# A change to a kernel

A Trainium2 kernel in raw Bass. Each change is traced through the code before it is run; then its result is given, and at the end why.

## The inputs

From the reference program:

~~~python
D_MODEL = 1024
BATCH = 1
SEQ = 256
DEPTH = 1
D_CONV = D_MODEL // 2
D_POOL = D_MODEL // 2
D_SC = D_MODEL // 2
CONV_A_K = 31
SC_K = 3
POOL_WINDOWS = (2, 4, 8, 16)
N_POOL_GROUPS = len(POOL_WINDOWS)
POOL_GROUP_DIM = D_POOL // N_POOL_GROUPS
POOL_OUT_DIM = D_MODEL // N_POOL_GROUPS
MAX_WINDOW = max(POOL_WINDOWS)
N_BRANCH = 3
PROJ_SPLITS = (D_CONV, 2 * D_CONV, 2 * D_CONV + D_POOL, 2 * D_CONV + D_POOL + D_SC,
               2 * D_CONV + D_POOL + 2 * D_SC, 2 * D_CONV + D_POOL + 3 * D_SC)
D_IN_PROJ = 2 * D_CONV + D_POOL + 3 * D_SC + N_BRANCH * D_MODEL
N_MEM = 256
XATTN_HEADS = 4
XATTN_HEAD_DIM = D_MODEL // XATTN_HEADS
MOE_GROUPS = 4
EXPERTS_PER_GROUP = 4
N_EXPERTS = MOE_GROUPS * EXPERTS_PER_GROUP
EXPERT_TOP_K = 2
D_EXPERT = D_MODEL // 4
EPS = 1e-6
GRID_W = 64
ATT_HEADS = 8
ATT_KV_HEADS = 2
ATT_HEAD_DIM = 64
ATT_Q_DIM = ATT_HEADS * ATT_HEAD_DIM
ATT_KV_DIM = ATT_KV_HEADS * ATT_HEAD_DIM
ATT_BLOCK = 128
ROPE_THETA = 10000.0
X_HEADS = 4
def setup_inputs(seed=0):
    out = dict(first_inputs(seed))
    for name, value in second_inputs(seed + 1).items():
        if name != "x":
            out[name + "_2"] = value
    return out
def setup_inputs(seed=0):
    import zlib
    import numpy as np
    out = dict(_drawn_inputs(seed))
    spreads = {}
    factors = {'pool_scale': 3.448,
     'norm_x_g': 8.0,
     'norm_mem_g': 3.503,
     'b_rg': 28.109,
     'b_re': 22.265,
     'q_norm_g_2': 8.0,
     'k_norm_g_2': 6.54,
     'conv_b_2': 3.912,
     'hg_lb_2': 2.778,
     'hg_out_norm_g_2': 3.006}
    for name, (base, spread) in spreads.items():
        noise = np.random.default_rng([zlib.crc32(name.encode()), seed]).standard_normal(out[name].shape)
        drawn = base * np.exp(spread * noise) if base else spread * noise
        out[name] = jnp.asarray(drawn.astype(out[name].dtype))
    for name, factor in factors.items():
        out[name] = (out[name] * factor).astype(out[name].dtype)
    return out
~~~

## The kernel

This version passes the check below. Parts that the changes do not touch are left out, as marked.

~~~python
from contextlib import ExitStack
import numpy as np
import concourse.bass as bass
from concourse import mybir
ALU = mybir.AluOpType
ACT = mybir.ActivationFunctionType
F32 = mybir.dt.float32
F32R = mybir.dt.float32r
BF16 = mybir.dt.bfloat16
I32 = mybir.dt.int32
AX_X = mybir.AxisListType.X
P = 128
T = 256
TT = T // P
D = 1024
DK = D // P
# ... lines 17 to 29 left out
EXPERTS = 16
# ... lines 31 to 33 left out
QH = 8
# ... lines 35 to 44 left out
C_K2 = C_XO1 + 4
C_MOE = C_K2 + 4
C_V2 = C_MOE + 3 * EXPERTS
# ... lines 48 to 82 left out
EXPERT_ORDER = tuple((p, j) for p, j in (
# ... lines 84 to 86 left out
def windows(p):
    return (p,) if p < 3 else (3, 4)
FIRST_PASS = [sum(len(windows(p)) for p, _ in EXPERT_ORDER[:n]) for n in range(EXPERTS + 1)]
def gate_half(n):
    return 2 * C_MOE + (6 * n - 2 if n else 0)
def down_half(n):
    return 2 * C_MOE + (6 * n + 8 if n < EXPERTS - 1 else 6 * n + 4)
MOE_HALVES = {}
for _n, (_p, _j) in enumerate(EXPERT_ORDER):
    for _h in range(4):
        MOE_HALVES[gate_half(_n) + _h] = (_p, 6 * _j + _h)
    for _h in range(2):
        MOE_HALVES[down_half(_n) + _h] = (_p, 6 * _j + 4 + _h)
assert sorted(MOE_HALVES) == list(range(2 * C_MOE, 2 * C_V2))
# ... lines 101 to 116 left out
for _name, _n in (("ident", 128), ("rcnt", 4 * PADW), ("cos", T), ("sin", T), ("rot", 128),
# ... lines 118 to 128 left out
def build(nc, stream, xt_in, memt_in, mem2t_in, small_in, const_in, mask_in, router_in, moe_in, out_t):
    ctx = ExitStack()
    with ctx:
        def sb(name, shape, dt=F32):
            return ctx.enter_context(nc.sbuf_tensor(name, shape, dt))
        def sem(name):
            return ctx.enter_context(nc.semaphore(name))
        psum = ctx.enter_context(nc.psum_tensor("psum", [P, 8, 512], F32))
# ... lines 137 to 141 left out
        sq = sb("sq", [P, DK, T])
        memn = sb("memn", [P, 2, DK, T])
# ... lines 144 to 159 left out
        cols = sb("cols", [P, 2, TT])
        lbt = sb("lbt", [P, 8, 8])
        WORK = 12800
        ACT_AT = 8192
        PAIR = DK * T
        area_at = -(-nc.sbuf_base // 32) * 32
        sb("area", [P, WORK + 4 * PAIR])
        def at(name, start, shape, dt):
            return nc.alloc_sbuf_tensor_at(name, shape, dt, offset=area_at + 4 * start)
        work = at("work", 0, [P, WORK], F32)
        xh, xl = (at(n, WORK + i * PAIR, [P, DK, T], F32R) for i, n in enumerate(("xh", "xl")))
        yh, yl = (at(n, WORK + (2 + i) * PAIR, [P, DK, T], F32R) for i, n in enumerate(("yh", "yl")))
        xpair = at("xpair", WORK, [P, 2 * PAIR], F32)
        ypair = at("ypair", WORK + 2 * PAIR, [P, 2 * PAIR], F32)
# ... lines 174 to 180 stand in the diff
        def f32(ap):
            return ap.bitcast(F32)
        def mc(name, n, i=0):
# ... lines 184 to 188 left out
        ident = cn("ident")
        ones = sb("ones", [P, P])[:]
        class Region:
            def __init__(self, start=0):
                self.at = start
            def __call__(self, *dims):
                n = int(np.prod(dims))
                v = work[:, self.at:self.at + n]
                self.at += n
                assert self.at <= WORK, self.at
# ... lines 199 to 212 left out
        merged = work[:, r.at - 8 * (T + PADW):r.at - 8 * (T + PADW) + DK * T].rearrange("p (a b) -> p a b", a=DK)
# ... lines 214 to 230 left out
        sg = r(2, T)
        hid = r(2, T)
# ... lines 233 to 261 left out
        start = r(4)
        order = r(4)
# ... lines 264 to 269 stand in the diff
        slot_of = nc.alloc_sbuf_tensor_at("slot_of", [P, TT, SLOTS], F32R, offset=sq_at)
        r = Region(0)
# ... lines 272 to 279 left out
        assert r.at <= 9216, r.at
# ... lines 281 to 286 left out
        aqk = memn[:, 0, 0:5, :]
        kdup = memn[:, 0, 5:7, :]
        asq2 = sq[:, 0:5, :]
        aqn = sq[:, 0:5, :]
# ... lines 291 to 295 left out
        assert r.at <= ACT_AT
# ... lines 297 to 308 left out
        router_split = sem("router_split")
# ... lines 310 to 319 left out
        xg_ready = sem("xg_ready")
# ... lines 321 to 323 left out
        sq_folded = sem("sq_folded")
# ... lines 325 to 327 left out
        memn_ready = sem("memn_ready")
# ... lines 329 to 350 left out
        turned = sem("probs_turned")
        copied = sem("probs_copied")
# ... lines 353 to 358 stand in the diff
        route_exp = sem("route_exp")
        counted = sem("counted")
# ... lines 361 to 365 left out
        turn_lo = sem("turn_lo")
# ... lines 367 to 369 left out
        silu_done = sem("silu_done")
        hid_made = sem("hid_made")
        hid_turned = sem("hid_turned")
        hid_hi = sem("hid_hi")
        hid_split = sem("hid_split")
# ... lines 375 to 424 left out
        class Splitter:
# ... lines 426 to 428 left out
            def upto(self, c):
                while self.next <= min(c, HALVES - 1):
                    self.issue(self.next, 0)
                    self.skip_to(self.next + 1)
# ... lines 433 to 438 left out
            return y[:, :, 0, :], y[:, :, 1, :]
        def two(ap):
# ... lines 441 to 446 stand in the diff
            return sum(gather_by_act(x) == gather_by_act(i) for x in range(i + 1))
        def gather_view(i):
# ... lines 449 to 463 left out
        def turn_units(u, heads, group, between):
# ... lines 465 to 467 left out
            return [u + i for i, what in enumerate(seq) if what == "turn"]
# ... lines 469 to 475 left out
        def _(sp):
            group_at = []
            def load(c):
                if c in MOE_HALVES:
# ... lines 480 to 486 left out
                    src = stream[bass.ds(group_at[p] * 24 + (2 * C_MOE + h), 1)].rearrange("a p w -> (a p) w")
# ... lines 488 to 490 left out
            for m in range(2):
                q = slice(4 * m, 4 * m + 4)
# ... lines 493 to 507 left out
        def _(pe):
# ... lines 509 to 519 left out
            def three(out, a_h, a_l, b_h, b_l, start, stop, **kw):
                matmul(out, a_h, b_h, start, False, **kw)
                matmul(out, a_h, b_l, False, False, **kw)
                return matmul(out, a_l, b_h, False, stop, **kw)
            def columns(out, slot, x):
                for k in range(DK):
                    w = slice(k * P, (k + 1) * P)
                    last = three(out, wh[:, slot, w], wl[:, slot, w], x[0][:, k, :], x[1][:, k, :], k == 0, k == DK - 1)
                return last
            def rows(out, slot, x):
                for t in range(TT):
                    for k in range(DK):
                        w = slice(k * P, (k + 1) * P)
                        q = slice(t * P, (t + 1) * P)
                        last = three(out(t), x[0][:, k, q], x[1][:, k, q], wh[:, slot, w], wl[:, slot, w],
# ... lines 535 to 543 left out
            def project_rows(n, x):
                u = units.take()
                free_bank(u)
                for j in range(2):
                    c = 2 * n + j
                    wait_split(c)
                    for t in range(TT):
                        q = slice(t * P, (t + 1) * P)
                        for kk in range(DK // 2):
                            k = j * DK // 2 + kk
                            w = slice(kk * 256, (kk + 1) * 256)
                            last = three(psum[:, u % UNITS, t * 256:(t + 1) * 256], x[0][:, k, q], x[1][:, k, q],
# ... lines 556 to 558 left out
            def project_two(n, x, ready):
                part = two_units(n, x, units.take(2), lambda k: pe.wait_ge(xg_ready, DK * ready + k + 1))
# ... lines 561 to 591 left out
            def stats(k, columns=False):
                if k:
                    pe.wait_ge(std_ready, k)
                for m in range(4):
                    pe.wait_ge(sq_folded, 4 * k + m + 1)
# ... lines 597 to 603 left out
            def attention(base, heads, group, scores, values, between=None):
# ... lines 605 to 609 left out
                def turn(h):
# ... lines 611 to 613 left out
                    for m in range(TT):
                        for t in range(TT):
                            last = nc.tensor.transpose(psum[:, u % UNITS, m * T + t * P:m * T + (t + 1) * P],
                                                       probs[:, (base + h) % 4, t, m * P:(m + 1) * P], ident)
# ... lines 618 to 631 left out
                def rest():
# ... lines 633 to 635 left out
                return early, rest
# ... lines 637 to 650 left out
            xg, yg = (xh, xl), (yh, yl)
            def project_native(n, x, tile_ready=None, midway=None):
                u = units.take()
                free_bank(u)
                for j in range(2):
                    c = 2 * n + j
                    wait_raw(c)
                    for k in range(DK):
                        if tile_ready and j == 0:
                            pe.wait_ge(tile_ready, k + 1)
                        if midway and j == 0 and k == 4:
                            midway()
                        last = matmul(psum[:, u % UNITS, j * T:(j + 1) * T], raw[:, c % RAW, k * P:(k + 1) * P],
                                      x[:, k, :], k == 0, k == DK - 1)
                    last.then_inc(half_done, 1)
            pe.wait_ge(ones_set, 1)
            project_native(C_WIN, xg32, xg_ready, lambda: stats(0))
            project_native(C_WIN + 1, xg32)
# ... lines 669 to 674 left out
            pe.wait_ge(memn_ready, 1)
            for m in range(4):
                project_native(C_K1 + m, memn[:, 0])
# ... lines 678 to 706 left out
            for m in range(4):
                for i, x in enumerate((actT, cy)):
# ... lines 709 to 726 left out
            early, rest = attention(0, 4, 1, cross_scores, cross_values)
            early()
            project(C_Q1 + 3, xg)
# ... lines 730 to 744 stand in the diff
                for m in range(4):
                    if t == 0:
                        pe.wait_ge(sq_folded, 4 * 4 + m + 1)
# ... lines 748 to 757 stand in the diff
            def gather_bank(i):
                if i >= 4:
# ... lines 760 to 764 left out
            def gather(i, ks, s0, n):
                b = gather_bank(i)
                for h, x in enumerate((turn_h, turn_l)):
                    for j, k in enumerate(ks):
                        at = (h * len(ks) + j) * n
                        for t in range(TT):
# ... lines 771 to 779 stand in the diff
            matmul(psum[:, STAT, 4:8], ones, ohg[:, 0, :], True, False)
# ... lines 781 to 789 stand in the diff
                gather(k, (k,), 0, 2 * P)
            project_native(C_K2 + 2, memn[:, 1])
            b = gather_bank(8)
            for t in range(TT):
                matmul(psum[:, b, t * P:(t + 1) * P], dest[:, t:t + 1].to_broadcast([P, P]), ident, True, True)
# ... lines 795 to 804 left out
            project_native(C_K2 + 3, memn[:, 1])
            assert units.n == U_V2, units.n
            def up_and_gate(n):
                p, _ = EXPERT_ORDER[n]
                for h in range(4):
                    c = gate_half(n) + h
                    wait_split(c)
# ... lines 812 to 817 stand in the diff
                            last = three(psum[:, 6 + q % 2, :], slots[:, 0, k, w * P:(w + 1) * P],
# ... lines 819 to 845 stand in the diff
            def scatter(w):
                pe.wait_ge(y_split, max(w + 1, 3))
# ... lines 848 to 854 left out
            pe.wait_ge(gather_act, gather_count(20))
            pe.wait_ge(gather_dve, gather_count(19))
# ... lines 857 to 865 stand in the diff
                pe.wait_ge(zeroed, 2)
                pe.wait_ge(std_ready, k)
                for b in range(4):
                    matmul(psum[:, ACC + b, :], zeros[:], zeros[:, 0:1].to_broadcast([P, 512]), True, True)
            def steps(first_chunk, count, ready, per_pass):
                u0 = units.n
                def down(c0, t, i, final=False):
                    pe.wait_ge(ready, i * 2 + (t + 1))
                    for k in range(2):
                        c = c0 + k
                        pe.wait_ge(rest_sem(c), i * per_pass + lo_count(c))
                        for o in range(DK):
                            w = slice(o * P, (o + 1) * P)
                            last = three(psum[:, ACC + o // 2, (o % 2) * T:(o % 2 + 1) * T],
# ... lines 880 to 904 left out
            project_rows(C_V2, yg)
            pe.wait_ge(x_new, 12)
            stats(5)
            for m in range(1, 4):
                project_rows(C_V2 + m, yg)
# ... lines 910 to 927 left out
            def head_row(heads, h, width):
                return ident[0:heads, h:h + 1].to_broadcast([heads, width])
# ... lines 930 to 981 left out
            early, rest = attention(4, QH, 2, gqa_scores, gqa_values, lambda h: level(h + 1))
# ... lines 983 to 1030 left out
            early, rest = attention(12, 4, 1, cross_scores, cross_values)
# ... lines 1032 to 1044 left out
        def _(act):
            def fn(out, in_, f, **kw):
                return nc.scalar.activation(out, in_, f, **kw)
# ... lines 1048 to 1051 left out
            def square_part(k, m, src, ready=None, base=0):
# ... lines 1053 to 1056 left out
                fn(sq[:, 2 * m:2 * m + 2, :], src[:, 2 * m:2 * m + 2, :], ACT.Square).then_inc(sq_ready, 1)
            def root(k, columns=False):
# ... lines 1059 to 1063 left out
                fn(std[:], psum[:, STAT, 0:T], ACT.Sqrt, scale=1.0 / D, bias=eps[:]).then_inc(std_ready, 1)
            def round_high(c, i):
# ... lines 1066 to 1068 left out
                nc.scalar.copy(wh[:, c % SPLIT, :], raw[:, c % RAW, :]).then_inc(hi_ready, 1)
            high = Splitter(round_high, lambda c: True)
# ... lines 1071 to 1077 left out
            high.upto(4)
            root(0)
            for m in range(4):
                act.wait_ge(xn_made, m + 1)
                nc.scalar.copy(xh[:, 2 * m:2 * m + 2, :], xn[:, 2 * m:2 * m + 2, :]).then_inc(xn_hi, 1)
            high.upto(5)
            act.dma_start(const[:], const_in).then_inc(s_cst, 16)
            act.dma_start(memn[:, 0], memt_in).then_inc(s_mem, 16)
            act.dma_start(memn[:, 1], mem2t_in).then_inc(s_mem2, 16)
# ... lines 1087 to 1089 left out
            fn(agate[:, 0:2, :], agate[:, 0:2, :], ACT.Sigmoid).then_inc(agate_sig, 1)
            def from_unit(n, u, out, f=ACT.Copy):
                after(n)
                act.wait_ge(half_done, 2 * n + 2)
                return fn(out, unit_view(u), f).then_inc(act_free, 1)
# ... lines 1095 to 1107 left out
            squares(1, memn[:, 0])
# ... lines 1109 to 1112 left out
            def split_memory(i, pair):
                act.wait_ge(memn_ready, i + 1)
                for m in range(4):
                    q = slice(2 * m, 2 * m + 2)
                    nc.scalar.copy(pair[:, q, :], memn[:, i, q, :]).then_inc(mem_hi, 1)
            act.wait_ge(half_done, 2 * C_K1)
            split_memory(0, xh)
            act.wait_ge(s_mem2, 16)
            squares(2, memn[:, 1])
# ... lines 1122 to 1126 left out
            for m in range(2):
                act.wait_ge(ln_centered, m + 1)
                fn(asq[:, 2 * m:2 * m + 2, :], aacc[:, 2 * m:2 * m + 2, :], ACT.Square).then_inc(ln_sq, 1)
            from_unit(C_V1 + 1, 29, vm[:, :, 256:512])
            act.wait_ge(ln_var, 1)
            fn(lnstd, psum[:, 5, 0:T], ACT.Sqrt, scale=1.0 / 512, bias=eps[:]).then_inc(ln_std, 1)
            act.wait_ge(ln_normed, 2)
            for c in range(4):
                fn(actT[:, c, :], aacc[:, c, :], ACT.Silu, scale=sm("ln_g", c), bias=sm("ln_b", c)).then_inc(a_act, 1)
            from_unit(C_V1 + 2, 30, vm[:, :, 512:768])
            def divide(hh):
                act.wait_ge(rsum_ready, hh + 1)
                for t in range(TT):
                    last = fn(probs[:, hh % 4, t, :], probs[:, hh % 4, t, :], ACT.Copy, scale=rsum[:, hh, t:t + 1])
                last.then_inc(probs_ready, 1)
            def copy_turned(hh, u):
# ... lines 1143 to 1145 left out
                nc.scalar.copy(probsT[:, hh % 3], unit_view(u)).then_inc(copied, 1)
            def exps(base, heads, scale, turn_units, start, end):
                for h in range(start, end):
# ... lines 1149 to 1152 left out
                    for t in range(TT):
                        last = fn(probs[:, hh % 4, t, :], psum[:, 4 + hh % SB, t * T:(t + 1) * T], ACT.Exp,
# ... lines 1155 to 1174 left out
            fn(lbt[:, 3:5, :], lbt[:, 1:3, :], ACT.Exp).then_inc(lb_exp, 1)
# ... lines 1176 to 1181 left out
            for n in range(C_XO1, C_K2):
                after(n)
                square_part(4, n - C_XO1, xT, x_new, 4)
            act.wait_ge(stats_done, 5)
            fn(cols[:, 0, :], psum[:, STAT, T:T + TT], ACT.Sqrt, scale=1.0 / D, bias=eps[:]).then_inc(std_ready, 1)
# ... lines 1187 to 1194 stand in the diff
                    for h in range(2):
                        nc.scalar.copy(slots[:, 0, 4 * h:4 * h + 4, w * P:(w + 1) * P],
                                       psum[:, (2 * i if p == 3 else 4) + h, :].rearrange("p (o s) -> p o s", o=4)
                                       ).then_inc(y_hi, 1)
            def take_key(m):
                act.wait_ge(half_done, 2 * (C_K2 + m) + 2)
                nc.scalar.copy(kT[:, 2 * m:2 * m + 2, :], unit_view(U_K2 + m)).then_inc(act_free, 1)
            def take_gathered(i):
                act.wait_ge(gathered, i + 1)
                out, got = gather_view(i)
# ... lines 1205 to 1214 stand in the diff
            act.wait_ge(dm_ready, 1)
            fn(ed[:], dm[:], ACT.Exp).then_inc(route_exp, 1)
# ... lines 1217 to 1233 stand in the diff
                    split_memory(1, yh)
            sum_high(3, EXPERTS - 1)
            high.upto(2 * C_V2 + 3)
            def loop_steps(first_chunk, count, step):
                passes = (count - 1) // 2
                last = 2 * (first_chunk + 2 + 3 * (count - 1)) + 3
                assert high.next == 2 * (first_chunk + 2) + 4, (high.next, first_chunk)
# ... lines 1241 to 1244 left out
                high.skip_to(2 * (first_chunk + 2) + 4 + PASS * whole)
                for t in range(2 * whole, count - 1):
                    step(t, 0)
                high.skip_to(2 * (first_chunk + 2 + 3 * (count - 1)) + 4)
            squares(5, xT, x_new, 8)
            after(C_V2)
            root(5)
            after(C_V2 + 1)
            for m in range(4):
                if m == 3:
                    after(C_V2 + 2)
                    after(C_V2 + 3)
# ... lines 1257 to 1261 left out
            for j in range(5):
# ... lines 1263 to 1265 left out
                fn(asq2[:, j, :], aqk[:, j, :], ACT.Square).then_inc(qk_sq, 1)
            after(C_WIN2 + 3)
            def forget_sigmoid(m, unit):
                act.wait_ge(unit_free, freed(unit + 1))
                f, k = ((ff, kf), (fb, kb))[m // 2]
                h = slice(2 * (m % 2), 2 * (m % 2) + 2)
                fn(k[:, h, :], f[:, h, :], ACT.Sigmoid, scale=-1.0)
                fn(f[:, h, :], f[:, h, :], ACT.Sigmoid).then_inc(f_sig, 1)
            act.wait_ge(qk_sum, 1)
            fn(cden[0:10, 0, :], psum[0:10, 4, 0:T], ACT.Sqrt, scale=1.0 / 64, bias=eps[0:10, :]).then_inc(qk_std, 1)
# ... lines 1276 to 1282 left out
            for m in range(2):
                after(C_WIN2 + 7 + m)
                act.wait_ge(unit_free, freed(U_WIN2 + 14 + m + 1))
                fn(qh[:, 2 * m:2 * m + 2, :], qh[:, 2 * m:2 * m + 2, :], ACT.Silu).then_inc(hq_act, 1)
# ... lines 1287 to 1290 left out
            for m in range(2):
                after(C_WIN2 + 11 + m)
                act.wait_ge(unit_free, freed(U_WIN2 + 18 + m + 1))
                fn(hgate[:, 2 * m:2 * m + 2, :], hgate[:, 2 * m:2 * m + 2, :], ACT.Silu).then_inc(hg_act, 1)
            exps(*heads, EARLY, QH)
            for hp in range(2):
                act.wait_ge(unit_free, freed(U_REC + hp + 1))
                fn(sq[:, 2 * hp:2 * hp + 2, :], mix2[:, 4 + 2 * hp:6 + 2 * hp, :], ACT.Square).then_inc(rec_sq, 1)
            act.wait_ge(rec_sum, 1)
            fn(cden[0:4, 0, :], psum[0:4, 4, 0:T], ACT.Sqrt, scale=1.0 / 128, bias=eps[0:4, :]).then_inc(rec_std, 1)
# ... lines 1301 to 1320 left out
            def ffn_centre(f, half, i):
                act.wait_ge(unit_free, i * 4 + freed(U_FFN + 2 * f + half + 1))
                for j in (2 * half, 2 * half + 1):
                    col = SMALL["ffn_w"] + 16 * f + 4 * j
                    fn(fconv[:, f % 2, j, :], upad2[:, f % 2, j, 1:T + 1], ACT.Identity,
                       scale=small[:, bass.ds(i * 32 + (col + 1), 1)],
                       bias=small[:, bass.ds(i * 32 + (col + 3), 1)]).then_inc(fcentre, 1)
            def ffn_silu(f, i):
                act.wait_ge(fconv_steps, i * 16 + (8 * f + 4))
                fn(fconv[:, f % 2, 0:2, :], fconv[:, f % 2, 0:2, :], ACT.Silu).then_inc(fsilu, 1)
# ... lines 1331 to 1344 left out
            high.upto(2 * C_FFN + 7)
# ... lines 1346 to 1352 left out
        def _(pool):
# ... lines 1354 to 1357 left out
            def subtract(c, i):
                pool.wait_ge(hi_ready, i * PASS + hi_count(c))
                nc.gpsimd.tensor_tensor(wl[:, c % SPLIT, :], raw[:, c % RAW, :], f32(wh[:, c % SPLIT, :]),
                                        ALU.subtract).then_inc(lo_pool, 1)
            rest = Splitter(subtract, lambda c: not on_dve(c))
            def after(n):
                rest.upto(2 * n + 1 + SPLIT)
            def fold(k, m):
                pool.wait_ge(sq_ready, 4 * k + m + 1)
                nc.gpsimd.tensor_tensor(sq[:, 2 * m, :], sq[:, 2 * m, :], sq[:, 2 * m + 1, :], ALU.add).then_inc(sq_folded, 1)
# ... lines 1368 to 1372 left out
            def stretch(end):
                first = rest.next
                passes = (end - first) // PASS
                with pool.Fori(0, passes) as i:
                    for c in range(first, first + PASS, 2):
                        subtract(c, i)
                rest.skip_to(first + passes * PASS)
                rest.upto(end - 1)
            for k, first in ((3, C_WO), (4, C_XO1)):
# ... lines 1382 to 1387 stand in the diff
            after(C_V2 + 1)
            for m in range(4):
                if m == 3:
                    after(C_V2 + 2)
                    after(C_V2 + 3)
# ... lines 1393 to 1428 left out
        def _(dve):
# ... lines 1430 to 1437 left out
            def tt(out, a, b, op):
                return v.tensor_tensor(out, a, b, op)
            def subtract(c, i):
                dve.wait_ge(hi_ready, i * PASS + hi_count(c))
                tt(wl[:, c % SPLIT, :], raw[:, c % RAW, :], f32(wh[:, c % SPLIT, :]), ALU.subtract).then_inc(lo_dve, 1)
            rest = Splitter(subtract, on_dve)
            def full(n):
                rest.upto(2 * n + 3)
                dve.wait_ge(half_done, 2 * n + 2)
            def after(n):
                rest.upto(2 * n + 1 + SPLIT)
# ... lines 1449 to 1456 left out
            def gain(name, m, also=None):
                for k in (2 * m, 2 * m + 1):
                    last = v.tensor_scalar(xh[:, k, :], xT[:, k, :], sm(name, k), None, ALU.mult)
# ... lines 1460 to 1462 left out
                for k in (2 * m, 2 * m + 1):
                    last = v.scalar_tensor_tensor(xl[:, k, :], xT[:, k, :], sm(name, k), f32(xh[:, k, :]),
                                                  ALU.mult, ALU.subtract)
                    last.then_inc(xg_ready, 1)
            def split(m, src, h, l, done, n):
                q = slice(2 * m, 2 * m + 2)
                v.tensor_copy(h[:, q, :], src).then_inc(done, 1)
                dve.wait_ge(done, n)
                return tt(l[:, q, :], src, f32(h[:, q, :]), ALU.subtract)
# ... lines 1472 to 1487 left out
            for m in range(4):
                dve.wait_ge(s_x[m // 2], 16)
                for k in (2 * m, 2 * m + 1):
                    v.tensor_scalar(xg32[:, k, :], xT[:, k, :], sm("mix_g", k), None, ALU.mult).then_inc(xg_ready, 1)
                dve.wait_ge(sq_ready, m + 1)
                tt(sq[:, 2 * m, :], sq[:, 2 * m, :], sq[:, 2 * m + 1, :], ALU.add).then_inc(sq_folded, 1)
            dve.wait_ge(xg_ready, DK)
            recip(0)
            dve.wait_ge(rstd_ready, 1)
            for m in range(4):
                q = slice(2 * m, 2 * m + 2)
                tt(xn[:, q, :], xg32[:, q, :], two(rstd[:, 0, :]), ALU.mult).then_inc(xn_made, 1)
            for m in range(4):
                q = slice(2 * m, 2 * m + 2)
                dve.wait_ge(xn_hi, m + 1)
                tt(xl[:, q, :], xn[:, q, :], f32(xh[:, q, :]), ALU.subtract).then_inc(xn_ready, 1)
# ... lines 1504 to 1536 left out
            def normalise_memory(i, name):
# ... lines 1538 to 1542 left out
                last.then_inc(memn_ready, 1)
# ... lines 1544 to 1552 left out
            def window_means():
# ... lines 1554 to 1558 left out
                tt(pT[:], pT[:], upad[:, :, PADW:W], ALU.subtract).then_inc(p_ready, 1)
# ... lines 1560 to 1614 left out
            for m in range(2):
                h = slice(2 * m, 2 * m + 2)
# ... lines 1617 to 1630 left out
            for m in range(4):
                full(C_MERGE + m)
                ua, uc = units.take(), units.take()
                q = slice(2 * m, 2 * m + 2)
                b = slice(2 * (m % 2), 2 * (m % 2) + 2)
# ... lines 1636 to 1642 left out
            for m in range(4):
                q = slice(2 * m, 2 * m + 2)
# ... lines 1645 to 1647 left out
                tt(yl[:, q, :], merged[:, q, :], f32(yh[:, q, :]), ALU.subtract).then_inc(merged_ready, 1)
# ... lines 1649 to 1662 left out
            tt(lbt[:, 1, :], l0, lbt[:, 0, :], ALU.subtract).then_inc(lb_steps, 1)
            tt(lbt[:, 2, :], l1, lbt[:, 0, :], ALU.subtract).then_inc(lb_steps, 1)
            def attention(base, heads, group, scale, take_out, meanwhile=None, between=None):
# ... lines 1666 to 1696 left out
                def rest():
# ... lines 1698 to 1700 left out
                return early, rest
            def cross_out(h, u):
                q = slice(2 * h, 2 * h + 2)
                link(v.tensor_copy(yh[:, q, :], unit_view(u)))
                return tt(yl[:, q, :], unit_view(u), f32(yh[:, q, :]), ALU.subtract)
# ... lines 1706 to 1720 left out
            dve.wait_ge(s_rt, 16)
            link(v.tensor_copy(router_h[:], router[:]))
            tt(router_l[:], router[:], f32(router_h[:]), ALU.subtract).then_inc(router_split, 1)
# ... lines 1724 to 1733 stand in the diff
                                              mc("bias", 20), ALU.mult, ALU.add)
            link(last)
            b4 = lambda ap: ap.to_broadcast([P, TT, 4])
# ... lines 1737 to 1740 left out
            link(v.tensor_reduce(eqm[:], eqp[:], AX_X, ALU.max))
            tt(ohg[:], eqp[:], b4(eqm[:]), ALU.is_equal).then_inc(groups_ready, 1)
            tt(gsub[:], lt[:, :, 0:4], b4(gmx[:]), ALU.subtract).then_inc(gsub_ready, 1)
# ... lines 1744 to 1750 stand in the diff
            dve.wait_ge(groups_ready, 1)
            for t in range(TT):
                last = tt(lprod[:, t, :].rearrange("p (g e) -> p g e", g=4),
# ... lines 1754 to 1792 left out
            tt(dm[:], m2[:], m1[:], ALU.subtract).then_inc(dm_ready, 1)
# ... lines 1794 to 1826 left out
                dve.wait_ge(loop_chain, in_loop[1] + in_loop[0])
            def hidden(b, gate, up, ready):
# ... lines 1829 to 1834 stand in the diff
                        dve.wait_ge(y_hi, 2 * w + h + 1)
                        q = slots[:, :, 4 * h:4 * h + 4, w * P:(w + 1) * P]
                        last = tt(q[:, 1], psum[:, (2 * i if p == 3 else 4) + h, :].rearrange("p (o s) -> p o s", o=4),
# ... lines 1838 to 1853 stand in the diff
                    split_memory(1, yh, yl)
            sum_low(3)
            units.take(4)
            assert units.n == U_V2, units.n
            def loop_steps(first_chunk, count, one, ahead):
                passes = (count - 1) // 2
                assert rest.next == 2 * (first_chunk + 2) + ahead, (rest.next, first_chunk)
# ... lines 1861 to 1868 left out
                rest.skip_to(2 * (first_chunk + 2) + ahead + PASS * whole)
# ... lines 1870 to 1875 left out
            copy_unit(C_V2, v_dst(0))
            recip(5)
            dve.wait_ge(rstd_ready, 6)
            for m in range(4):
# ... lines 1880 to 1886 left out
                if m:
                    copy_unit(C_V2 + m, v_dst(m))
# ... lines 1889 to 1891 left out
            v.reciprocal(cols[:, 1, :], cols[:, 0, :]).then_inc(rcol_ready, 1)
# ... lines 1893 to 1903 left out
            def take_rows(n, dst):
                full(n)
                u = units.take()
                for t in range(TT):
                    last = v.tensor_scalar(dst[:, t, :], psum[:, u % UNITS, t * 256:(t + 1) * 256],
                                           cols[:, 1, t:t + 1], None, ALU.mult)
# ... lines 1910 to 1920 left out
            for t in range(TT):
                last = v.tensor_scalar(av2[:, t, :], psum[:, u % UNITS, T + t * P:T + (t + 1) * P],
                                       cols[:, 1, t:t + 1], None, ALU.mult)
# ... lines 1924 to 1929 left out
            for n, j0 in enumerate((0, 2, 4)):
# ... lines 1931 to 1938 left out
            for n, j0 in enumerate((0, 2, 4)):
# ... lines 1940 to 1986 left out
            def collect(i):
                if i:
                    dve.wait_ge(unit_free, freed(collected[0]))
                for hp in range(2):
# ... lines 1991 to 1993 left out
                    at = hp * 4 * T
                    step_c, at = (P, at + P) if i == 8 else (T + P, at)
# ... lines 1996 to 2025 left out
            for hp in range(2):
# ... lines 2027 to 2034 left out
                tt(yl[:, p, :], q, f32(yh[:, p, :]), ALU.subtract).then_inc(rec_ready, 1)
# ... lines 2036 to 2132 left out
    def put(name, a, at=0):
# ... lines 2134 to 2167 left out
    def units(at, w, order, c0=0, cut=halves):
# ... lines 2169 to 2175 left out
    for suffix, k, v, last, q, o in (("", C_K1, C_V1, C_V1B, C_Q1, C_XO1), ("_2", C_K2, C_V2, C_V2 + 3, C_Q2, C_XO2)):
# ... lines 2177 to 2201 left out
    def put(name, x, at=0):
# ... lines 2203 to 2261 left out
~~~

## The check

Each version is built for the chip and then run in the instruction-level simulator with its race detector on. The run must end, and the outputs must be finite and agree with the reference within bounds. A version can fail by a data race, a semaphore race, a deadlock, NaN or inf, wrong values, a read of memory that it has not written, or a refusal by the build. The simulator fills memory that was never written with NaN and refuses most reads of bytes that still belong to an earlier tile. The race detector takes semaphore waits and drains, with what follows from them, as order. Queue order serves between TensorE's matmuls and transposes, except in the row-tile case below; on another engine it does not order a compute instruction's write after an earlier compute instruction's read, whatever the distance. It also counts as data races, when nothing orders them, two engines on one PSUM bank and 32-partition quadrant, reads included; two matmuls from different row tiles of one tiling mode into one bank and quadrant; and two Pool instructions in which different Q7 cores both read or both write the same 16 partitions, the cores being counted from each operand's start partition. A wait on an engine's compute instruction covers its earlier compute instructions. Most reads of SBUF or PSUM bytes last written under another tensor's name are refused, padding included.

## Change 1, to the kernel above

~~~diff
--- before.py
+++ after.py
@@ -174,7 +174,7 @@
         slots = at("slots", 0, [P, 2, DK, SLOTS], F32R)
         turn_h, turn_l = (at(n, WORK + (2 + i) * PAIR, [P, TT, D], F32R) for i, n in enumerate(("turn_h", "turn_l")))
         back = at("back", WORK, [P, 5, T], F32R)
-        hid_h, hid_l = (at(n, WORK + 5 * T + i * 512, [P, 2, 2, P], F32R) for i, n in enumerate(("hid_h", "hid_l")))
+        hid_h, hid_l = (at(n, WORK + 5 * T + i * 1024, [P, 4, 2, P], F32R) for i, n in enumerate(("hid_h", "hid_l")))
         ident_r = at("ident_r", 11584, [P, P], F32R)
         act_h, act_l = (at(n, ACT_AT + i * 4 * T, [P, 2, 2, T], F32R) for i, n in enumerate(("act_h", "act_l")))
         router_h, router_l = (at(n, 10240 + i * DK * 20, [P, DK, 20], F32R) for i, n in enumerate(("router_h", "router_l")))
@@ -264,6 +264,7 @@
         place = r(TT, 4)
         dest = r(TT)
         gslot = r(5, 4)
+        logits = sq[:, 1, :]
         order_i = at("order_i", WORK - 8, [P, 4], I32)
         assert r.at <= WORK - 8
         moe_const = vm_flat
@@ -353,6 +354,9 @@
         o_done = sem("o_done")
         s_moe = sem("moe_const_loaded")
         logits_done = sem("logits_done")
+        logits_ready = sem("logits_ready")
+        logits_turned = sem("logits_turned")
+        first_done = sem("first_of_two_done")
         groups_ready = sem("groups_ready")
         gsub_ready = sem("gsub_ready")
         dm_ready = sem("dm_ready")
@@ -441,6 +445,8 @@
             return ap.unsqueeze(1).to_broadcast([P, 2, T])
         def unit_view(u):
             return psum[:, u % UNITS, :].rearrange("p (j t) -> p j t", j=2)
+        def turn_bank(t):
+            return (4, 2)[t]
         def gather_by_act(i):
             return i % 2 == 0 and i != 8
         def gather_count(i):
@@ -730,15 +736,11 @@
             assert units.n == U_ATT1, units.n
             rest()
             project_heads(C_XO1)
-            for t in range(TT):
-                q = slice(t * P, (t + 1) * P)
-                for k in range(DK):
-                    if t == 0:
-                        pe.wait_ge(xg_ready, DK * 2 + k + 1)
-                        if k == 0:
-                            pe.wait_ge(router_split, 2)
-                    last = three(psum[:, 6, 20 * t:20 * (t + 1)], xh[:, k, q], xl[:, k, q],
-                                 router_h[:, k, :], router_l[:, k, :], k == 0, k == DK - 1)
+            pe.wait_ge(router_split, 2)
+            for k in range(DK):
+                pe.wait_ge(xg_ready, DK * 2 + k + 1)
+                last = three(psum[0:20, 6, 0:T], router_h[:, k, :], router_l[:, k, :], xh[:, k, :], xl[:, k, :],
+                             k == 0, k == DK - 1)
             last.then_inc(logits_done, 1)
             pe.wait_ge(std_ready, 4)
             for t in range(TT):
@@ -748,10 +750,15 @@
                     last = matmul(psum[:, STAT, T + t:T + t + 1], sq[:, 2 * m, t * P:(t + 1) * P], ones[:, 0:1],
                                   m == 0, m == 3)
             last.then_inc(stats_done, 1)
+            pe.wait_ge(logits_ready, 1)
+            for t in range(TT):
+                last = nc.tensor.transpose(psum[:, 6, t * 20:(t + 1) * 20], logits[0:20, t * P:(t + 1) * P],
+                                           ident[0:20, 0:20])
+            last.then_inc(logits_turned, 1)
             def turn_x(t):
                 q = slice(t * P, (t + 1) * P)
                 for k in range(DK):
-                    out = psum[:, 4 + k // 4, (k % 4) * P:(k % 4 + 1) * P]
+                    out = psum[:, turn_bank(t) + k // 4, (k % 4) * P:(k % 4 + 1) * P]
                     matmul(out, xh[:, k, q], ident_r[:], k % 4 == 0, False, skip_group_check=True)
                     last = matmul(out, xl[:, k, q], ident_r[:], False, True, skip_group_check=True)
                 last.then_inc(x_turned, 1)
@@ -771,9 +778,8 @@
                             last = matmul(psum[:, b, at:at + n], x[:, t, k * P:(k + 1) * P], slot_of[:, t, s0:s0 + n],
                                           t == 0, t == TT - 1)
                 last.then_inc(gathered, 1)
-            turn_x(0)
-            pe.wait_ge(memn_ready, 2)
-            project_native(C_K2, memn[:, 1])
+            for t in range(TT):
+                turn_x(t)
             pe.wait_ge(groups_ready, 1)
             pe.wait_ge(s_moe, 16)
             matmul(psum[:, STAT, 0:4], mc("earlier", P), ohg[:, 0, :], True, True)
@@ -781,9 +787,9 @@
             matmul(psum[:, STAT, 4:8], mc("earlier", P), ohg[:, 1, :], False, True)
             matmul(psum[:, STAT, 8:12], ones, ohg[:, 0, :], True, False)
             matmul(psum[:, STAT, 8:12], ones, ohg[:, 1, :], False, True).then_inc(counted, 1)
-            pe.wait_ge(turn_lo, 2)
-            turn_x(1)
-            project_native(C_K2 + 1, memn[:, 1])
+            pe.wait_ge(memn_ready, 2)
+            for m in range(2):
+                project_native(C_K2 + m, memn[:, 1])
             pe.wait_ge(slot_ready, TT)
             pe.wait_ge(turn_lo, 4)
             for k in range(DK):
@@ -812,6 +818,8 @@
                     for q, w in enumerate(windows(p), FIRST_PASS[n]):
                         if h == 0 and q >= 2:
                             pe.wait_ge(hid_split, q - 1)
+                        if h == 3 and p == 3 and w == 4:
+                            last.then_inc(first_done, 1)
                         for kk in range(2):
                             k = 2 * h + kk
                             col = slice(kk * 512, (kk + 1) * 512)
@@ -819,27 +827,26 @@
                                          slots[:, 1, k, w * P:(w + 1) * P], wh[:, c % SPLIT, col], wl[:, c % SPLIT, col],
                                          k == 0, k == DK - 1)
                     last.then_inc(half_done, 1)
-            def turn_hidden(n):
-                for q in range(FIRST_PASS[n], FIRST_PASS[n + 1]):
-                    pe.wait_ge(hid_made, q + 1)
-                    for f in range(2):
-                        last = nc.tensor.transpose(psum[:, 6 + q % 2, f * P:(f + 1) * P], hid[:, q % 2, f * P:(f + 1) * P],
-                                                   ident)
-                    last.then_inc(hid_turned, 1)
-            def expert_down(n):
+            def turn_hidden(q):
+                pe.wait_ge(hid_made, q + 1)
+                for f in range(2):
+                    last = nc.tensor.transpose(psum[:, 6 + q % 2, f * P:(f + 1) * P], hid[:, q % 2, f * P:(f + 1) * P],
+                                               ident)
+                last.then_inc(hid_turned, 1)
+            def expert_down(n, fs):
                 p, j = EXPERT_ORDER[n]
                 if p == 3 and j == 0:
                     pe.wait_ge(act_free, act_count(U_K2 + 3))
                 elif p and j == 0:
                     pe.wait_ge(y_split, p)
-                for f in range(2):
+                for f in fs:
                     c = down_half(n) + f
                     wait_split(c)
                     for i, q in enumerate(range(FIRST_PASS[n], FIRST_PASS[n + 1])):
                         pe.wait_ge(hid_split, q + 1)
                         for h in range(2):
                             col = slice(h * 512, (h + 1) * 512)
-                            last = three(psum[:, (2 * i if p == 3 else 4) + h, :], hid_h[:, q % 2, f, :], hid_l[:, q % 2, f, :],
+                            last = three(psum[:, (2 * i if p == 3 else 4) + h, :], hid_h[:, q % 4, f, :], hid_l[:, q % 4, f, :],
                                          wh[:, c % SPLIT, col], wl[:, c % SPLIT, col],
                                          j == 0 and f == 0, j == 3 and f == 1)
                     last.then_inc(half_done, 1)
@@ -857,9 +864,13 @@
             for n in range(EXPERTS):
                 up_and_gate(n)
                 if n:
-                    expert_down(n - 1)
-                turn_hidden(n)
-            expert_down(EXPERTS - 1)
+                    expert_down(n - 1, (0,))
+                turn_hidden(FIRST_PASS[n])
+                if n:
+                    expert_down(n - 1, (1,))
+                if EXPERT_ORDER[n][0] == 3:
+                    turn_hidden(FIRST_PASS[n] + 1)
+            expert_down(EXPERTS - 1, (0, 1))
             for w in range(5):
                 scatter(w)
             def clear_sums(k):
@@ -1187,8 +1198,14 @@
             def turn_high(t):
                 act.wait_ge(x_turned, t + 1)
                 for h in range(2):
-                    fn(turn_h[:, t, h * 512:(h + 1) * 512], psum[:, 4 + h, :], ACT.Copy,
+                    fn(turn_h[:, t, h * 512:(h + 1) * 512], psum[:, turn_bank(t) + h, :], ACT.Copy,
                        scale=cols[:, 1, t:t + 1]).then_inc(turn_hi, 1)
+            def expert_silu(q):
+                fn(sg[:, q % 2, :], psum[:, 6 + q % 2, 0:T], ACT.Silu).then_inc(silu_done, 1)
+            def hidden_high(q):
+                act.wait_ge(hid_turned, q + 1)
+                nc.scalar.copy(hid_h[:, q % 4], psum[:, 6 + q % 2, 0:T].rearrange("p (f s) -> p f s", f=2)
+                               ).then_inc(hid_hi, 1)
             def sum_high(p, n):
                 act.wait_ge(half_done, down_half(n) + 2)
                 for i, w in enumerate(windows(p)):
@@ -1205,10 +1222,10 @@
                 nc.scalar.copy(out, got).then_inc(gather_act, 1)
             act.wait_ge(rstd_ready, 5)
             turn_high(0)
+            turn_high(1)
             act.wait_ge(gsub_ready, 1)
             fn(gexp[:], gsub[:], ACT.Exp).then_inc(route_exp, 1)
             take_key(0)
-            turn_high(1)
             take_key(1)
             for i in (0, 2, 4, 6):
                 take_gathered(i)
@@ -1217,17 +1234,22 @@
             take_key(2)
             for i in range(10, 21, 2):
                 take_gathered(i)
+            high.upto(2 * C_MOE + 3)
             take_key(3)
             for n, (p, j) in enumerate(EXPERT_ORDER):
+                q = FIRST_PASS[n]
                 high.upto(gate_half(n) + 6)
+                if p == 3:
+                    act.wait_ge(first_done, j + 1)
+                    expert_silu(q)
                 act.wait_ge(half_done, gate_half(n) + 4)
-                for q in range(FIRST_PASS[n], FIRST_PASS[n + 1]):
-                    fn(sg[:, q % 2, :], psum[:, 6 + q % 2, 0:T], ACT.Silu).then_inc(silu_done, 1)
+                expert_silu(FIRST_PASS[n + 1] - 1)
+                high.upto(gate_half(n) + 7)
+                hidden_high(q)
+                high.upto(gate_half(n) + 8)
+                if p == 3:
+                    hidden_high(q + 1)
                 high.upto(gate_half(n) + 9)
-                for q in range(FIRST_PASS[n], FIRST_PASS[n + 1]):
-                    act.wait_ge(hid_turned, q + 1)
-                    nc.scalar.copy(hid_h[:, q % 2], psum[:, 6 + q % 2, 0:T].rearrange("p (f s) -> p f s", f=2)
-                                   ).then_inc(hid_hi, 1)
                 if n and EXPERT_ORDER[n - 1][1] == 3:
                     sum_high(EXPERT_ORDER[n - 1][0], n - 1)
                 if n == 12:
@@ -1382,6 +1404,7 @@
                 for m in range(4):
                     after(first + m)
                     fold(k, m)
+            rest.upto(2 * C_V2 + 3)
             for m in range(4):
                 fold(5, m)
             after(C_V2)
@@ -1724,10 +1747,13 @@
             dve.wait_ge(s_cst, 16)
             v.tensor_copy(ident_r[:], ident).then_inc(router_split, 1)
             residual(C_XO1, "ffn_g")
+            dve.wait_ge(logits_done, 1)
+            dve.wait_ge(sq_folded, 4 * 4 + 1)
+            v.tensor_copy(logits[0:20, :], psum[0:20, 6, 0:T]).then_inc(logits_ready, 1)
             dve.wait_ge(std_ready, 5)
             v.reciprocal(cols[:, 1, :], cols[:, 0, :]).then_inc(rstd_ready, 1)
             dve.wait_ge(rstd_ready, 5)
-            dve.wait_ge(logits_done, 1)
+            dve.wait_ge(logits_turned, 1)
             dve.wait_ge(s_moe, 16)
             for t in range(TT):
                 last = v.scalar_tensor_tensor(lt[:, t, :], psum[:, 6, 20 * t:20 * (t + 1)], cols[:, 1, t:t + 1],
@@ -1744,7 +1770,7 @@
             def turn_low(t):
                 for h in range(2):
                     dve.wait_ge(turn_hi, 2 * t + h + 1)
-                    v.scalar_tensor_tensor(turn_l[:, t, h * 512:(h + 1) * 512], psum[:, 4 + h, :], cols[:, 1, t:t + 1],
+                    v.scalar_tensor_tensor(turn_l[:, t, h * 512:(h + 1) * 512], psum[:, turn_bank(t) + h, :], cols[:, 1, t:t + 1],
                                            f32(turn_h[:, t, h * 512:(h + 1) * 512]), ALU.mult, ALU.subtract
                                            ).then_inc(turn_lo, 1)
             turn_low(0)
@@ -1829,6 +1855,10 @@
                 link_free(tt(up, gate, up, ALU.mult))
                 link_free(v.tensor_copy(act_h[:, b], up))
                 tt(act_l[:, b], up, f32(act_h[:, b]), ALU.subtract).then_inc(ready, 1)
+            def hidden_low(q):
+                dve.wait_ge(hid_hi, q + 1)
+                tt(hid_l[:, q % 4], psum[:, 6 + q % 2, 0:T].rearrange("p (f s) -> p f s", f=2),
+                   f32(hid_h[:, q % 4]), ALU.subtract).then_inc(hid_split, 1)
             def sum_low(p):
                 for i, w in enumerate(windows(p)):
                     for h in range(2):
@@ -1838,16 +1868,18 @@
                                   f32(q[:, 0]), ALU.subtract)
                     last.then_inc(y_split, 1)
             for n, (p, j) in enumerate(EXPERT_ORDER):
-                rest.upto(gate_half(n) + 6)
-                for w, q in zip(windows(p), range(FIRST_PASS[n], FIRST_PASS[n + 1])):
+                q0 = FIRST_PASS[n]
+                rest.upto(gate_half(n) + 5)
+                for q, w in enumerate(windows(p), q0):
                     dve.wait_ge(silu_done, q + 1)
                     v.scalar_tensor_tensor(hid[:, q % 2, :], psum[:, 6 + q % 2, T:2 * T], gslot[:, w, j:j + 1],
                                            sg[:, q % 2, :], ALU.mult, ALU.mult).then_inc(hid_made, 1)
+                rest.upto(gate_half(n) + 6)
+                if p == 3:
+                    hidden_low(q0)
+                rest.upto(gate_half(n) + 7)
+                hidden_low(FIRST_PASS[n + 1] - 1)
                 rest.upto(gate_half(n) + 9)
-                for q in range(FIRST_PASS[n], FIRST_PASS[n + 1]):
-                    dve.wait_ge(hid_hi, q + 1)
-                    tt(hid_l[:, q % 2], psum[:, 6 + q % 2, 0:T].rearrange("p (f s) -> p f s", f=2),
-                       f32(hid_h[:, q % 2]), ALU.subtract).then_inc(hid_split, 1)
                 if n and EXPERT_ORDER[n - 1][1] == 3:
                     sum_low(EXPERT_ORDER[n - 1][0])
                 if n == 12:
~~~

### Trace

1. Hunks in order.
- `hid_h`, `hid_l`: two slots become four, 1024 words each, from `WORK + 1280`.
- `logits = sq[:, 1, :]`; three new semaphores; `turn_bank(t)` gives 4, then 2.
- PE: router product is transposed into `psum[0:20, 6, 0:T]`, turned back after `logits_ready`; both `turn_x` come first, then counts, then K2 chunks 0 and 1.
- PE experts: `first_done`; `turn_hidden` per pass; `expert_down` per half.
- ACT: `turn_high(1)` moves up; `expert_silu` and `hidden_high`; earlier `high.upto` calls.
- Pool: `rest.upto(2 * C_V2 + 3)` before `fold(5, m)`.
- DVE: copies logits, waits `logits_turned`; `hidden_low`, finer `rest.upto`.

2. Space of the hidden tiles. `hid_h` covers WORK+1280..2304, `hid_l` 2304..3328. `back` ends at WORK+1280 and `turn_h` begins at WORK+4096. The new part lies in `xl` (2048..4096). Its last printed reader is `turn_x(1)`. ACT's first `hid_h` write follows `turn_high(1)`, which waits `x_turned` 2. No overlap in time is left there.

3. Router product. Stationary `router_h[:, k, :]` is 128x20, moving `xh[:, k, :]` is 128x256, so the output is 20x256, one KiB in bank 6. k=0 waits `xg_ready` 17, k=7 waits 24; the start flag is only on k=0. Both operands remain F32R, and the output starts at partition 0. The shapes agree. The gain is in xg, and the per-token root is still applied by `cols[:, 1, t:t+1]` after the turn.

4. Who else holds `sq[:, 1, :]`? ACT squares part m=0 writes it, Pool's fold 0 reads it as `sq[:, 2 * m + 1, :]`. DVE waits `sq_folded` 17, which is exactly the first fold of k=4, then writes rows 0:20. PE's statistics read only even rows of `sq`. PE waits `logits_ready`, and transposes 20x128 with `ident[0:20, 0:20]` to 128x20. Only the 20 written partitions are read, under the name `sq`. `slot_of`, laid over sq, is written by DVE after its `logits_turned` wait.

5. Bank 6: PE writes, DVE reads after `logits_done`, PE overwrites after `logits_ready`, DVE reads after `logits_turned`. Both transposes share one row tile at partition 0. The next user is the gathering, after `slot_ready`. Meanwhile statistics go to STAT, as in the original placement beside a bank 6 read. Each turn of bank 6 has its semaphore.

6. Could the new DVE wait form a cycle? DVE waits `logits_done` after `residual`; PE needs `xg_ready` 24 and `router_split` 2, both issued before. Folds need ACT squares, fed by `x_new`. Then PE issues `stats_done`, ACT the root, and PE needs only `logits_ready`. Nothing returns to a later DVE instruction.

7. `turn_x(1)` writes banks 2 and 3, which are unit banks. Had the XO1 units been drained? `logits_ready` is on a DVE instruction after `residual(C_XO1, ...)`, so those reads are covered. Then K2 chunks 0 and 1 are projected with no wait on `turn_lo` 4. Do they land in banks 2 or 3? The start unit `U_K2` is defined in left-out lines. Visible numbers: V1+1 is unit 29 and V1+2 is 30, so V1 begins at 28; the following printed groups (two projections times four, merge pairs, Q1, four heads' turn and value, XO1) come in fours, as far as printed. With four units this puts K2+0 and K2+1 in banks 0 and 1. K2+2 comes after `pe.wait_ge(turn_lo, 4)`. No collision is shown, though the exact start is not printed.

8. ACT order: `turn_high(1)` before the `gsub` exponent. It needs `x_turned` 2, and PE issues both turns with no wait between. DVE's `turn_low(0)` reads banks 4, 5 while ACT reads 2, 3. `turn_lo` still reaches 4 through DVE. The removed `turn_lo` 2 wait guarded reuse of banks 4, 5, which `turn_bank` removes.

9. Chunk sequence with B = 2*C_MOE: gate(0)=0..3, gate(1)=4..7, down(0)=8,9, gate(2)=10..13, down(14)=92,93, down(15)=94,95. `assert high.next == 2 * (first_chunk + 2) + 4` together with `after` fits SPLIT = 4, so from chunk 4 of this sequence on a high split of c needs chunk c-4 finished.

10. Trip n=0: ACT to 6 needs chunk 2 done; silu(0) follows chunk 3; DVE makes hid 0 after lows to 5; PE turns it; ACT `upto(8)` needs chunk 4, first of gate(1), whose low DVE has made. `upto(9)` needs 5. No wait for a later act.

11. Trip n=5 (g=28): PE runs 28..31, down f0 chunk 32, turn(5), down f1 chunk 33. ACT `upto(35)` needs 31; `hidden_high(5)` needs turn(5), which needs chunk 32, whose low DVE made by `upto(gate+5)`. ACT 36 needs chunk 32, 37 needs 33. DVE splits 34, 35 before `hidden_low(5)`, with their highs issued before `hidden_high`. It closes. down(4) has j=0 and waits `y_split` 1, made in DVE's trip 4.

12. Trip n=13 (g=76): passes 14, 15. `first_done` 2 is attached to the last matmul of pass 14 at h=3, before pass 15's; j+1 = 2. ACT reads bank 6 while PE writes bank 7. PE's turn(14) waits `hid_made` 15, covering silu and the DVE product. Turn(15) follows down f1; ACT `upto(84)` needs chunk 80 (f0) only, so `hidden_high(15)` is reachable. DVE `hidden_low(14)` waits `hid_hi` 15.

13. Slot reuse: pass 16 (n=14) writes slot 0, last read for pass 12 by down(12), ended in trip 13 at chunk g+5, which ACT's `upto(g+9)` waited on. Pass 14 uses slot 2, formerly pass 10. `hid` and `sg` have two slots: pass q-2 was turned before. PE's bank reuse waits `hid_split` q-1. Each holds.

14. Last trip n=15 (g=88): `upto(96)` needs 92, `upto(97)` needs 93; both come before down(15). Passes 18, 19 use slots 2, 3. Then `high.upto(2 * C_V2 + 3)` needs 95.

15. ACT's early `high.upto(B + 3)` at most needs K2+3 finished; PE does not need `take_key(3)` until down(12). Pool's `rest.upto` waits for V2 highs, issued by ACT before `squares(5)`, hence before any fold 5. If Pool had owned MoE chunks, the former program would have stuck at fold 5, so those chunks belong to DVE.

16. Weighing: no fault is found. The riskiest access is `turn_x(1)` into banks 2 and 3; the prior readers are closed by `pe.wait_ge(logits_ready, 1)` and the later reuse by `pe.wait_ge(turn_lo, 4)`, with K2's first banks unprinted. The forecast is a pass.

Verdict before the run: it passes the check (chance of passing: 83 in 100).

### Result

The version passed the check. It also gave the right result on a Trainium2 chip.

## Why change 1 passed

A near version failed with a data race:

~~~text
RaceCondition: Single-core race (core 0)
WRITE(hid_h_60) without proper synchronization with prior op READ(hid_h_60) which is PE instruction #2516, but this WRITE is only synchronized with PE instructions through #2511.
Prior Instruction I-4160 :  PE Matmult out=[dt.float32@psum_set+512:[[4096, 128], [1, 512]]] in=[dt.float32r@wl_set+1536:[[4096, 128], [1, 512]], dt.float32r@hid_h_60_set+384:[[512, 128], [1, 128]]] start_tensor_calc=False stop_tensor_calc=False tile_size=(128, 128) tile_position=(0, 0) 
[cut]
~~~

From that version to this one:

~~~diff
--- before.py
+++ after.py
@@ -175,5 +175,5 @@
         turn_h, turn_l = (at(n, WORK + (2 + i) * PAIR, [P, TT, D], F32R) for i, n in enumerate(("turn_h", "turn_l")))
         back = at("back", WORK, [P, 5, T], F32R)
-        hid_h, hid_l = (at(n, WORK + 5 * T + i * 512, [P, 2, 2, P], F32R) for i, n in enumerate(("hid_h", "hid_l")))
+        hid_h, hid_l = (at(n, WORK + 5 * T + i * 1024, [P, 4, 2, P], F32R) for i, n in enumerate(("hid_h", "hid_l")))
         ident_r = at("ident_r", 11584, [P, P], F32R)
         act_h, act_l = (at(n, ACT_AT + i * 4 * T, [P, 2, 2, T], F32R) for i, n in enumerate(("act_h", "act_l")))
@@ -847,5 +847,5 @@
                         for h in range(2):
                             col = slice(h * 512, (h + 1) * 512)
-                            last = three(psum[:, (2 * i if p == 3 else 4) + h, :], hid_h[:, q % 2, f, :], hid_l[:, q % 2, f, :],
+                            last = three(psum[:, (2 * i if p == 3 else 4) + h, :], hid_h[:, q % 4, f, :], hid_l[:, q % 4, f, :],
                                          wh[:, c % SPLIT, col], wl[:, c % SPLIT, col],
                                          j == 0 and f == 0, j == 3 and f == 1)
@@ -1205,5 +1205,5 @@
             def hidden_high(q):
                 act.wait_ge(hid_turned, q + 1)
-                nc.scalar.copy(hid_h[:, q % 2], psum[:, 6 + q % 2, 0:T].rearrange("p (f s) -> p f s", f=2)
+                nc.scalar.copy(hid_h[:, q % 4], psum[:, 6 + q % 2, 0:T].rearrange("p (f s) -> p f s", f=2)
                                ).then_inc(hid_hi, 1)
             def sum_high(p, n):
@@ -1858,6 +1858,6 @@
             def hidden_low(q):
                 dve.wait_ge(hid_hi, q + 1)
-                tt(hid_l[:, q % 2], psum[:, 6 + q % 2, 0:T].rearrange("p (f s) -> p f s", f=2),
-                   f32(hid_h[:, q % 2]), ALU.subtract).then_inc(hid_split, 1)
+                tt(hid_l[:, q % 4], psum[:, 6 + q % 2, 0:T].rearrange("p (f s) -> p f s", f=2),
+                   f32(hid_h[:, q % 4]), ALU.subtract).then_inc(hid_split, 1)
             def sum_low(p):
                 for i, w in enumerate(windows(p)):
~~~

The easiest place to break is the new PE order. `turn_hidden(FIRST_PASS[n])` now precedes `expert_down(n - 1, (1,))`, and `hidden_high(q)` waits only for `hid_turned`, so ACT may write pass q's high part while PE still reads for expert n-1.

If expert n-1 has p == 3, its passes are q-2 and q-1. With `q % 2`, pass q takes the slot of q-2. With `q % 4` it takes that of q-4, whose downs belong to expert n-2 or earlier and precede this turn on PE. For a second pass q+1, the slot is that of q-3, also older than expert n-1. `hid_l` follows through `hid_hi`.

The near version's message fits. `hid_h_60_set+384` is slot 1, f = 1, and `psum_set+512` is bank 1, hence i = 0, h = 1 of a p == 3 expert. If #2511 is the awaited last transpose, #2516 is the fifth matmul after it: the second of `three` at h = 1. The write is likely `hidden_high` two passes later.

The rule comes from the check and message: ACT's wait covers PE only up to the awaited instruction.

The trace in hindsight. The forecast was right. Step 13 decided it: it tested slot reuse and found the older pass finished, but on a guessed order.
Steps 11 to 13 rested on the left-out `EXPERT_ORDER`, read as p == 3 in trips 12 to 15. That gives first passes 12, 14, 16, 18, all even; the message shows a p == 3 first pass in slot 1, so at least one is odd. Step 13's "last read for pass 12 by down(12)" is therefore unproved; the q-4 argument needs no order. Step 15 used the same guess: four p == 3 experts, one with an odd first pass, cannot all lie in trips 12 to 15, so the p == 3, j == 0 expert, whose down waits for `take_key(3)`, comes before down(12). ACT still issues `take_key(3)` ahead of its expert loop. Its use of four slots never named that two would race.
Step 7 guessed K2's banks and step 15 inferred who owns the MoE chunks; the simulator pass settles both for the check.

To carry over. When a consumer's second half is moved behind the next producer's trigger, count how many passes can be live at once, two-pass experts included, and compare that with the buffer's slots before trusting the producer's wait.
